# A change to a kernel

A Trainium2 kernel in raw Bass. Each change is traced through the code before it is run; then its result is given, and at the end why.

## The inputs

From the reference program:

~~~python
D_MODEL = 2048
BATCH = 1
SEQ = 256
DEPTH = 2
DEC_BATCH = 8
DEC_SEQ = 4
PAST_LEN = 2048
PAGE_SIZE = 128
HEAD_DIM = 128
H_A = 4
H_B = 4
H_C = 8
D_A = H_A * HEAD_DIM
D_B = H_B * HEAD_DIM
D_C = H_C * HEAD_DIM
D_MIX = D_A + D_B + D_C
D_FF = 4 * D_MODEL
CONV_W = 4
CHUNK = 64
ROPE_BASE = 10000.0
GATE_SOFTCAP = 15.0
NORM_EPS = 1e-6
IN_SPLITS = (D_A, D_A, D_A, D_A, H_A, H_A, D_B, D_B, D_B, D_B, D_C, D_C, D_C, D_C, H_C, H_C)
N_IN = 4 * D_A + 2 * H_A + 4 * D_B + 4 * D_C + 2 * H_C
kernel_name = 'hybrid_mlstm_retention_gdn_decoder_step'
_drawn_inputs = setup_inputs
def setup_inputs(seed: int = 0) -> dict:
    key = jax.random.key(seed)
    ks = jax.random.split(key, 24)
    f32 = jnp.float32
    nrm = lambda k, shape, s: jax.random.normal(k, shape, f32) * s
    gain = lambda k, n: 1.0 + 0.02 * jax.random.normal(k, (DEPTH, n), f32)
    dt = jnp.exp(jax.random.uniform(ks[20], (DEPTH, H_C), f32, math.log(1e-3), math.log(1e-1)))
    gate_bias = jnp.concatenate([
        -1.0 + 0.1 * jax.random.normal(ks[21], (DEPTH, H_A), f32),
        jnp.linspace(3.0, 6.0, H_A, dtype=f32)[None, :] + 0.1 * jax.random.normal(ks[22], (DEPTH, H_A), f32)], axis=-1)
    return {
        'x_prompt': nrm(ks[0], (BATCH, SEQ, D_MODEL), 1.0),
        'x_sample': nrm(ks[1], (DEC_BATCH, DEC_SEQ, D_MODEL), 1.0),
        'state_mlstm_C': nrm(ks[2], (DEPTH, DEC_BATCH, H_A, HEAD_DIM, HEAD_DIM), 0.3),
        'state_mlstm_n': nrm(ks[3], (DEPTH, DEC_BATCH, H_A, HEAD_DIM), 0.3),
        'state_mlstm_m': nrm(ks[4], (DEPTH, DEC_BATCH, H_A), 0.5),
        'state_ret_S': nrm(ks[5], (DEPTH, DEC_BATCH, H_B, HEAD_DIM, HEAD_DIM), 0.5),
        'state_gdn_S': nrm(ks[6], (DEPTH, DEC_BATCH, H_C, HEAD_DIM, HEAD_DIM), 0.1),
        'state_gdn_conv': nrm(ks[7], (DEPTH, DEC_BATCH, CONV_W - 1, 3 * D_C), 1.0),
        'norm_mix_pre': gain(ks[8], D_MODEL),
        'norm_mix_post': gain(ks[9], D_MODEL),
        'norm_mlp_pre': gain(ks[10], D_MODEL),
        'norm_mlp_post': gain(ks[11], D_MODEL),
        'w_in': nrm(ks[12], (DEPTH, D_MODEL, N_IN), D_MODEL ** -0.5),
        'mlstm_gate_bias': gate_bias,
        'gdn_conv_w': nrm(ks[13], (DEPTH, CONV_W, 3 * D_C), CONV_W ** -0.5),
        'gdn_A_log': jnp.log(jax.random.uniform(ks[14], (DEPTH, H_C), f32, 1.0, 16.0)),
        'gdn_dt_bias': dt + jnp.log(-jnp.expm1(-dt)),
        'norm_mlstm': gain(ks[15], D_A),
        'norm_ret': gain(ks[16], D_B),
        'norm_gdn': gain(ks[17], HEAD_DIM),
        'w_out': nrm(ks[18], (DEPTH, D_MIX, D_MODEL), D_MIX ** -0.5),
        'w_up': nrm(ks[19], (DEPTH, D_MODEL, D_FF), D_MODEL ** -0.5),
        'w_down': nrm(ks[23], (DEPTH, D_FF, D_MODEL), D_FF ** -0.5),
    }
def setup_inputs(seed=0):
    import zlib
    import numpy as np
    out = dict(_drawn_inputs(seed))
    spreads = {}
    factors = {'norm_mlp_pre': 2.786,
     'norm_mlp_post': 3.193,
     'norm_mlstm': 28.154,
     'norm_ret': 25.849,
     'norm_gdn': 20.699,
     'norm_mix_post': 2.853}
    for name, (base, spread) in spreads.items():
        noise = np.random.default_rng([zlib.crc32(name.encode()), seed]).standard_normal(out[name].shape)
        drawn = base * np.exp(spread * noise) if base else spread * noise
        out[name] = __import__('jax').numpy.asarray(drawn.astype(out[name].dtype))
    for name, factor in factors.items():
        out[name] = (out[name] * factor).astype(out[name].dtype)
    return out
~~~

## The kernel

This version passes the check below. Parts that the changes do not touch are left out, as marked.

~~~python
from contextlib import ExitStack
import numpy as np
import concourse.bass as bass
from concourse import mybir
F32 = mybir.dt.float32
F32R = mybir.dt.float32r
ACT = mybir.ActivationFunctionType
ALU = mybir.AluOpType
DEPTH = 2
D_MODEL = 2048
D_FF = 4 * D_MODEL
HD = 128
SEQ = 256
NB = 8
DS = 4
NS = NB * DS
T = SEQ + NS
TILES = ((0, 128, 128), (128, 256, 128), (256, 288, 32))
NC_ = D_MODEL // HD
H_C, H_B, H_A = 8, 4, 4
HEADS = H_C + H_B + H_A
SCALE = HD ** -0.5
# ... lines 23 to 29 left out
LEVELS = 5
# ... lines 31 to 34 left out
CB_N = CB_P + NB * (DS + CONVW - 1)
CO = CB_N - (CONVW - 1)
EXT_P = SEQ + 1
EXT = EXT_P + NB * (DS + 1)
AUX_GAIN, AUX_TAP, AUX_STATE = 0, 1, 16
# ... lines 40 to 46 stand in the diff
LAST_SLOTS = {0: 0, 1: 1, 2: 2, 3: 3, 4: 4, 5: 5, 8: 6, 10: 6}
def shape_constants():
# ... lines 49 to 65 left out
    pair = np.zeros((HD, 2), f)
# ... lines 67 to 75 left out
    for h in range(H_B):
        dist = t[None, :] - i[:, None]
        dmat[:, h, :SEQ] = np.where(dist >= 0, np.exp(np.maximum(dist, 0) * lg[h]), 0.0)
        ds = np.arange(NS)[None, :] - np.arange(NS)[:, None]
# ... lines 80 to 98 left out
def build(nc, d):
    with ExitStack() as ctx:
        def sb(name, shape, dt=F32):
            return ctx.enter_context(nc.sbuf_tensor(name, shape, dt))
        sems = {}
        def sem(name):
            if name not in sems:
                sems[name] = ctx.enter_context(nc.semaphore(name))
            return sems[name]
        X = sb("X", [128, NC_, T])
        Y = sb("Y", [128, NC_, T])
# ... lines 110 to 113 left out
        WL = [sb(f"WL{i}", [128, NC_, HD], F32R) for i in range(2)]
# ... lines 115 to 117 left out
        ONES = sb("ONES", [128, HD])
        S, RS = sb("S", [128, T]), sb("RS", [128, T])
        EPSC = sb("EPSC", [128, 1])
# ... lines 121 to 125 left out
        Z = [sb(f"Z{i}", [128, 4, T]) for i in range(2)]
        AUX = [sb(f"AUX{i}", [128, AUXW]) for i in range(2)]
        BC = [sb(f"BC{i}", [128, BCW]) for i in range(2)]
        SIN = sb("SIN", [128, NB, HD])
# ... lines 130 to 145 left out
        XT = scratch([128, T])
        Q2 = scratch([128, T])
        RS4 = scratch([128, HD])
        scratch([128, 64])
        TR = scratch([128, 4, HD])
        V_ = scratch([128, 3, HD])
# ... lines 152 to 154 left out
        DX = scratch([128, T])
        QK2 = scratch([128, 2, T])
        assert ybase[0] <= NC_ * T
        KS4, VS4 = XT[:, 0:HD], XT[:, HD:2 * HD]
        NX, NX_S = DX, Y[:].rearrange("p c t -> p (c t)")[:, dx_at + SEQ:dx_at + SEQ + HD]
        CB = sb("CB", [128, 3, CB_N])
        CB0 = CB[:, :, 0:CONVW - 1]
        AE = sb("AE", [128, 6, CO])
        ACC, EE = AE[:, 0:3], AE[:, 3:6]
        QKG = sb("QKG", [128, 2, T])
        AM = sb("AM", [128, T])
        SC = sb("SC", [128, 416])
        PMS = sb("PMS", [128, T + HD])
        PM, S1 = PMS[:, 0:T], PMS[:, T:T + HD]
        XM, XM_S = PM, PMS[:, SEQ:SEQ + HD]
        RHS = sb("RHS", [128, 2, HD])
        SMALLS = sb("SMALLS", [128, HD])
        SMALL = SMALLS[:, 0:2 * NS].rearrange("p (a b) -> p a b", b=NS)
        SQH, LG, GATE = [sb(n, [128, T]) for n in ("SQH", "LG", "GATE")]
# ... lines 174 to 179 stand in the diff
        ZG, GE, GT, GU = SC[:, 0:T], PM, DX, QKG[:, 0]
        ROWA, ROWB = Z[1][:, 3], yf[:, 1568:1568 + T]
        AR, EM, IR = [Z[1][0:H_A, j] for j in range(3)]
        EXTF, EXTI, EXTM = [yf[0:H_A, j:j + EXT] for j in (2048, 2848, 2848 + EXT)]
        F0, MC = QKG[0:H_A, 1], AM[0:H_A, :]
        UPE = [ACC[:, 0, 0:T], ACC[:, 1, 0:T]]
        UPT = [EE[:, 0, 0:T], EE[:, 1, 0:T]]
        PU = [ctx.enter_context(nc.psum_tensor(f"PU{i}", [128, 512], F32)) for i in range(2)]
        PABCD = ctx.enter_context(nc.psum_tensor("PABCD", [128, 4, 512], F32))
        PE_ = ctx.enter_context(nc.psum_tensor("PE_", [128, 512], F32))
        PF = ctx.enter_context(nc.psum_tensor("PF", [128, 512], F32))
        PA, PB, PC, PD = [PABCD[:, i] for i in range(4)]
# ... lines 192 to 252 left out
        def aux_count(kind, x):
            n, nk, hk, par, pair = x
# ... lines 255 to 260 left out
        def _(sp):
            def load(c, unit):
                k = slice(4 * c, 4 * c + 4)
                src = d["w"][unit, :, k] if isinstance(unit, int) else d["w"][bass.ds(unit, 1), :, k].rearrange("a p k m -> p (a k) m")
# ... lines 265 to 303 left out
                pool.wait_ge(sem("state_in"), 16 * (n + 1))
                pool.wait_ge(sem("state_ready"), n + 1)
# ... lines 306 to 322 left out
                pool.dma_start(d["bc"][l * HEADS + H_C:l * HEADS + H_C + H_B], d["k_rows"]).then_inc(sem("ret_rows_out"), 16)
# ... lines 324 to 361 left out
        def _(pe):
            def mm(out, lhsT, rhs, start=True, stop=True):
                return nc.tensor.matmul(out, lhsT, rhs, start=start, stop=stop, skip_group_check=True)
            def turn(out, in_):
                return nc.tensor.transpose(out, in_, IDENT)
            def unit_part(Q, t, kind, l, x):
# ... lines 368 to 373 left out
                for k in (2 * kk, 2 * kk + 1):
# ... lines 375 to 383 left out
                    last = mm(PU[s % 2][:, 0:T], WL[s % 2][:, k], hi[:, k], False, k == NC_ - 1)
                if kk == 7:
                    last.then_inc(sem("unit_done"), 1)
            def norm_sum(e, c, slot, first=False, last=False):
                pe.wait_ge(sem("squares"), NC_ * e + c + 1)
                mm(PC[:, 0:T], ONES[:], SQ[:, slot], first, last).then_inc(sem("squares_summed"), 1)
# ... lines 390 to 401 stand in the diff
                    pe.wait_ge(*gate("weights", l))
# ... lines 403 to 422 left out
            def linear_head(step, kind, x):
                n, nk, hk, par, pair = x
                mls = kind == "mls"
# ... lines 426 to 429 left out
                    pe.wait_ge(sem("head_done"), n + 1)
                if step == 0 and not mls:
                    pe.wait_ge(sem("z_ready"), 4 * n + 4)
                    pe.wait_ge(sem("state_ready"), n + 1)
                    mm(PC[:, 0:T], con["c_rot"][:], z[:, 0])
                    mm(PD[:, 0:T], con["c_rot"][:], z[:, 1]).then_inc(sem("ret_rotated"), 1)
                if step == 2:
                    if mls:
                        pe.wait_ge(sem("z_ready"), 4 * n + 4)
                    else:
                        pe.wait_ge(sem("ret_qk"), 3 * (nk + 1))
                    pe.wait_ge(sem("state_ready"), n + 1)
                    pe.wait_ge(sem("k_spread"), n + 1)
                    pe.wait_ge(sem(f"{kind}_v_spread"), nk + 1)
                    for dst, src, spread in ((PA, k, KS4), (PB, v, VS4)):
                        for j in range(2):
                            turn(dst[:, j * HD:(j + 1) * HD], src[:, j * HD:(j + 1) * HD])
                        last = turn(dst[:, SEQ:SEQ + HD], spread)
                    last.then_inc(sem("kv_turned"), 1)
# ... lines 449 to 455 left out
                    pe.wait_ge(sem("state_in"), 16 * (n + 1))
# ... lines 457 to 461 left out
                    i.then_inc(sem("state_read"), 1)
# ... lines 463 to 487 left out
                pe.wait_ge(sem("head_squares"), n + 1)
# ... lines 489 to 496 left out
            def gdn_front(t, x):
                n, nk, hk, par, pair = x
                for c, slot in ((0, 20), (1, 24)):
                    if t == slot:
# ... lines 501 to 503 left out
                        mm(PE_[:, 0:T], ONES[:], EE[:, c, 0:T]).then_inc(sem("gdn_sums"), 1)
            def gdn_head(t, x):
                n, nk, hk, par, pair = x
# ... lines 507 to 523 stand in the diff
                        i = mm(PC[:, a:b], kt, k[:, a:b])
                    i.then_inc(sem("gdn_kk"), 1)
                    pe.wait_ge(sem("head_done"), n + 1)
# ... lines 527 to 532 stand in the diff
                        i = turn(PD[:, j * HD:(j + 1) * HD], src)
                    i.then_inc(sem("gdn_root_turned"), 1)
                if t == ROOT_SLOT + 1:
# ... lines 536 to 538 left out
                    i.then_inc(sem("gdn_root_square"), 1)
                if t == ROOT_SLOT + 2:
# ... lines 541 to 552 stand in the diff
                        else:
                            pe.wait_ge(sem("gdn_inverse"), LEVELS * nk + lev)
# ... lines 555 to 591 stand in the diff
                    pe.wait_ge(sem("gdn_probs"), 2 * (nk + 1))
                    mm(PF[:, 0:HD], U_[:, 0], SC[:, 0:HD], False, False)
                    mm(PF[:, HD:SEQ], S1, QKG[:, 0, HD:SEQ], False, False)
# ... lines 595 to 603 stand in the diff
                if kind == "gdn":
                    gdn_head(t, x)
                elif kind in ("ret", "mls"):
                    for step, slot in (LAST_SLOTS if last else LINEAR_SLOTS).items():
# ... lines 608 to 611 left out
            def quad(Q, kind, l, x, front=None, last_head=None):
                for t in range(SLOTS):
# ... lines 614 to 616 left out
                    if last_head:
                        mixer(t, "mls", l, last_head, last=True)
                    if front:
                        gdn_front(t, front)
            pe.sem_inc(sem("unit_done"), 2)
# ... lines 622 to 628 stand in the diff
            def fn(out, in_, f=ACT.Copy, **kw):
                return nc.scalar.activation(out, in_, f, **kw)
# ... lines 631 to 637 left out
            def prenorm(l, e, gain):
# ... lines 639 to 642 left out
                for i in range(NC_ + 3):
                    c = i
                    if c < NC_:
                        if e == 0 and c % 4 == 0:
                            act.wait_ge(sem(f"x_in{c // 4}"), 16)
                        if c % 2 == 0:
                            act.wait_ge(sem("x_updated"), 16 * l + 4 * e + c // 2 + 1)
# ... lines 650 to 676 stand in the diff
                    act.wait_ge(sem("gate_in"), 16 * 4 * (l + 1))
                    fn(GP[:, 1:2], GP[:, 1:2], ACT.Exp).then_inc(gate("rate", 0)[0], 1)
                if t == 17:
                    act.wait_ge(*gate("biased", l))
                    fn(GE[0:64], ZG[0:64], ACT.Exp, scale=2.0 / SOFTCAP).then_inc(gate("tanh_exp", 0)[0], 1)
                    fn(GE[64:96], ZG[64:96], ACT.Copy, scale=0.0, bias=1.0).then_inc(gate("idle_rows", 0)[0], 1)
                    fn(GE[96:128], ZG[96:128], ACT.Exp, scale=-1.0).then_inc(gate("beta_exp", 0)[0], 1)
# ... lines 684 to 700 left out
            def store_prompt_state(n):
                act.wait_ge(sem("state_kept"), n + 1)
                act.dma_start(d["sout"][bass.ds(n, 1), :, 0:HD].rearrange("a p e -> p (a e)"), SOUT[:]).then_inc(sem("prompt_out"), 16)
            def spread(out, a, name):
                fn(out.rearrange("p (r t) -> p r t", t=NS), a[:, SEQ:T].unsqueeze(1).to_broadcast([128, 4, NS])).then_inc(sem(name), 1)
            def gate_exp(n, par):
                act.wait_ge(sem("z_ready"), 4 * n + 4)
                fn(GATE[:], Z[par][:, 3], ACT.Exp, scale=-1.0).then_inc(sem("gate_exp"), 1)
            def gate_log(n):
                act.wait_ge(sem("gate_sum"), n + 1)
                fn(LG[:], GATE[:], ACT.Ln).then_inc(sem("gate_log"), 1)
            def head_scale(n):
                act.wait_ge(sem("head_sums"), n + 1)
                fn(SQH[:], PF[:, 0:T], ACT.Ln, scale=1.0 / HD, bias=EPSC[:, 0:1]).then_inc(sem("head_log"), 1)
                act.wait_ge(sem("scale_log"), n + 1)
                fn(GATE[:], LG[:], ACT.Exp, scale=-1.0).then_inc(sem("head_scale"), 1)
            def linear_head(step, kind, x):
                n, nk, hk, par, pair = x
                mls = kind == "mls"
# ... lines 720 to 735 left out
                    act.wait_ge(sem("kv_turned"), n + 1)
# ... lines 737 to 756 left out
                    fn(SQH[:], HHD[:], ACT.Square).then_inc(sem("head_squares"), 1)
                if step == 8:
                    head_scale(n)
            def gdn_front(t, x):
                n, nk, hk, par, pair = x
                z = Z[par]
                for c in range(3):
                    first = CONV_SLOTS[c]
                    if t == first:
                        act.wait_ge(sem("z_ready"), 4 * n + c + 1)
                        if c == 0:
                            act.wait_ge(sem(f"aux_in{par}"), aux_count("gdn", x))
# ... lines 769 to 781 left out
                    if t == first + 7 and c < 2:
                        act.wait_ge(sem("gdn_qkv"), 6 * nk + 2 * c + 2)
                        fn(EE[:, c, 0:T], z[:, c], ACT.Square).then_inc(sem("gdn_squares"), 1)
                for c, slot in ((0, 21), (1, 25)):
                    if t == slot:
                        act.wait_ge(sem("gdn_sums"), 2 * nk + c + 1)
# ... lines 788 to 793 stand in the diff
                    fn(CNEW[:, :, 0:3], CB[:, :, SEQ:SEQ + 3]).then_inc(sem("cnew_ready"), 1)
                    cs = CB[:, :, CB_P:CB_N].rearrange("p c (b w) -> p c b w", b=NB)
                    for c in range(3):
                        fn(CNEW[:, c, 3:].rearrange("p (b w) -> p b w", b=NB), cs[:, c, :, DS:]).then_inc(sem("cnew_ready"), 1)
                if t == 31:
                    act.wait_ge(sem("cnew_ready"), 4 * (nk + 1))
                    act.dma_start(d["cnew"][bass.ds(nk, 1)].rearrange("a p w -> p (a w)"),
                                  CNEW[:].rearrange("p c w -> p (c w)")).then_inc(sem("cnew_out"), 16)
# ... lines 802 to 809 stand in the diff
                    fn(DX, DX, ACT.Exp, scale=-1.0).then_inc(sem("gdn_decay"), 1)
                    act.wait_ge(sem("gdn_dx2"), 3 * (nk + 1))
                    fn(SC[:, 0:T], SC[:, 0:T], ACT.Exp).then_inc(sem("gdn_decay2"), 1)
                if t == 5:
                    act.wait_ge(sem("kv_turned"), n + 1)
                    act.wait_ge(sem("gdn_cur"), 3 * (nk + 1))
                for j, (a, b, m) in enumerate(TILES):
                    if t == 5 + j:
                        fn(KW[:, j], PA[:, j * HD:(j + 1) * HD], scale=CUR[:, j, 2:3]).then_inc(sem("gdn_kept"), 1)
                        fn(V_[:, j], PB[:, j * HD:(j + 1) * HD], scale=CUR[:, j, 1:2]).then_inc(sem("gdn_kept"), 1)
                if t == ROOT_SLOT:
                    act.wait_ge(sem("gdn_root_turned"), nk + 1)
# ... lines 822 to 843 stand in the diff
                    act.wait_ge(sem("gdn_u1"), nk + 1)
# ... lines 845 to 852 stand in the diff
                if kind == "gdn":
                    gdn_head(t, x)
                elif kind in ("ret", "mls"):
                    for step, slot in (LAST_SLOTS if last else LINEAR_SLOTS).items():
# ... lines 857 to 860 left out
            def quad(Q, kind, l, x, front=None, last_head=None):
                for t in range(SLOTS):
# ... lines 863 to 868 left out
                    if kind in ("out", "down_last") and c == 7:
                        output_squares(t, kind, l, x)
                    if kind in ("up", "up_first") and c == 7:
                        act.wait_ge(sem("up_relu"), up_units(l, x, s) + 1)
                        fn(UPT[s % 2], UPE[s % 2], ACT.Square).then_inc(sem("up_square"), 1)
# ... lines 874 to 883 stand in the diff
            walk(act, lambda l: prenorm(l, 0, NG0), quad, after_out, after_mlp)
# ... lines 885 to 888 left out
        def _(dve):
            tt, ts, stt = nc.vector.tensor_tensor, nc.vector.tensor_scalar, nc.vector.scalar_tensor_tensor
# ... lines 891 to 905 left out
                    dve.wait_ge(sem("rs_ready"), e + 1)
# ... lines 907 to 911 left out
            def gates(t, l):
# ... lines 913 to 918 left out
                    dve.wait_ge(sem("s_ready"), 2 * l + 1)
# ... lines 920 to 996 left out
                if t == 31:
                    dve.wait_ge(*gate("turned", l))
                    for dst, src in ((COLA, PE_), (COLB, PF)):
                        nc.vector.tensor_copy(dst[:, 0:2].rearrange("p a b -> p (a b)"), src[:, 0:SEQ]).then_inc(gate("cols", 0)[0], 1)
                        nc.vector.tensor_copy(dst[0:NS, 2], src[0:NS, SEQ:SEQ + HD]).then_inc(gate("cols", 0)[0], 1)
                    for dst, src, c in ((COLA, PE_, 32), (COLB, PF, 64)):
                        for r in range(1, 4):
                            nc.vector.tensor_copy(dst[NS * r:NS * r + NS, 2, c:c + 32], src[0:NS, SEQ + c:SEQ + c + 32])\
                                .then_inc(gate("cols", 0)[0], 1)
# ... lines 1006 to 1015 stand in the diff
                y = YY
                if silu:
                    tt(HHD[:], YY, Z[par][:, 3], ALU.mult).then_inc(sem("y_gated"), 1)
                    y = HHD
                return y
            def store_u(n, l, c, y):
                ts(UH[:, c].rearrange("p a t -> p (a t)"), y[:], 1.0, None, ALU.mult).then_inc(sem("uh_head"), 1)
                dve.wait_ge(sem("uh_head"), n + 1)
                tt(UL[:, c].rearrange("p a t -> p (a t)"), y[:], UH[:, c].rearrange("p a t -> p (a t)").bitcast(F32), ALU.subtract)\
                    .then_inc(sem("ul_ready"), 1)
                dve.wait_ge(sem("ul_ready"), l * (NC_ * MLP_Q) + n + 1)
                dve.sem_inc(sem("head_done"), 1)
            def add_state(n):
                dve.wait_ge(sem("sample_state"), n + 1)
                dve.wait_ge(sem("state_decayed"), n + 1)
                dve.wait_ge(sem("state_kept"), n + 1)
                dec = CDEC.rearrange("p (r b) e -> p r (b e)", b=2)
                tt(dec, dec, PABCD[:, :, 0:2 * HD], ALU.add).then_inc(sem("state_ready"), 1)
            def chunk_of(kind, hk):
                base = {"gdn": 0, "ret": H_C, "mls": H_C + H_B}[kind]
                return bass.ds(base + hk, 1)
            def linear_head(step, kind, l, x):
                n, nk, hk, par, pair = x
                mls = kind == "mls"
                z, bc, aux = Z[par], BC[par], AUX[par]
# ... lines 1041 to 1087 left out
                if step == 3:
                    dve.wait_ge(sem(f"{kind}_out"), nk + 1)
                    if mls:
# ... lines 1091 to 1103 left out
                        tt(NOUT[:, 1:], NOUT[:, 1:], PD[:, HD + 1:HD + 1 + NB], ALU.add).then_inc(sem("mls_nout"), 1)
                        nc.vector.tensor_copy(NOUT[:, 0:1], PD[:, HD:HD + 1]).then_inc(sem("mls_nout"), 1)
                    else:
                        nc.vector.tensor_copy(YY, PF[:, 0:T]).then_inc(sem("ret_kept_out"), 1)
                if step == 4 and not mls:
# ... lines 1109 to 1115 stand in the diff
                if step == 10:
                    add_state(n)
            def silu_count(l, kind, hk):
                return l * (H_C + H_B) + (H_C if kind == "ret" else 0) + hk + 1
            def gdn_head(t, l, x):
                n, nk, hk, par, pair = x
                bc = BC[par]
# ... lines 1123 to 1128 left out
                    dve.wait_ge(sem(f"bc_in{par}"), aux_count("gdn", x))
# ... lines 1130 to 1134 left out
                if t == 3:
# ... lines 1136 to 1142 left out
                    tt(NX, EYES[:], XM, ALU.subtract).then_inc(sem("gdn_root"), 1)
                    dve.wait_ge(sem("scores"), n + 1)
                    dve.wait_ge(sem("gdn_decay2"), nk + 1)
                    stt(SC[:, 0:SEQ], PF[:, 0:SEQ], SCALE, SC[:, 0:SEQ], ALU.mult, ALU.mult).then_inc(sem("gdn_scores"), 1)
                    stt(SC[:, SEQ:T], PF[:, SEQ:T], SCALE, SC[:, SEQ:T], ALU.mult, ALU.mult).then_inc(sem("gdn_scores"), 1)
# ... lines 1148 to 1156 stand in the diff
                    tt(sc, sc, con["c_causal"][:].unsqueeze(1).to_broadcast([128, 2, HD]), ALU.mult).then_inc(sem("gdn_probs"), 1)
                    tt(SC[:, SEQ:T], SC[:, SEQ:T], con["c_causal_s"][:], ALU.mult).then_inc(sem("gdn_probs"), 1)
                if INVERSE_SLOT <= t < INVERSE_SLOT + 2 * LEVELS:
                    lev, second = divmod(t - INVERSE_SLOT, 2)
                    mask = con["c_levels"]
                    if not second:
                        dve.wait_ge(sem("gdn_P"), LEVELS * nk + lev + 1)
                        tt(PM[:, 0:SEQ].rearrange("p (a b) -> p a b", a=2), PD[:, 0:SEQ].rearrange("p (a b) -> p a b", a=2),
# ... lines 1165 to 1179 stand in the diff
                if t == 23:
                    dve.wait_ge(sem("gdn_ks"), nk + 1)
                    stt(RHS[:, 0], PB[:, HD:2 * HD], CUR[:, 1, 1:2], V_[:, 1], ALU.mult, ALU.subtract).then_inc(sem("gdn_rhs"), 1)
                if t == 26:
                    dve.wait_ge(sem("prompt_state"), n + 1)
                    dve.wait_ge(sem("gdn_s1_kept"), nk + 1)
                    dve.wait_ge(sem("prompt_out"), 16 * (n + 1))
# ... lines 1187 to 1197 stand in the diff
                for c in range(3):
                    first = CONV_SLOTS[c]
                    taps = TAPS_A_SLOT[c]
                    if first < t <= first + CONVW // taps:
# ... lines 1202 to 1215 left out
                        tt(z[:, c, 0:SEQ], ACC[:, c, 0:SEQ], EE[:, c, 0:SEQ], ALU.mult).then_inc(sem("gdn_qkv"), 1)
                        tt(z[:, c, SEQ:T].rearrange("p (b t) -> p b t", b=NB), samples(ACC, c), samples(EE, c), ALU.mult)\
                            .then_inc(sem("gdn_qkv"), 1)
# ... lines 1219 to 1221 left out
                        tt(QK2[:, c], z[:, c], EE[:, c, 0:T], ALU.mult).then_inc(sem("gdn_qk"), 1)
# ... lines 1223 to 1225 left out
            def evac(Q, s, kind, l, x):
# ... lines 1227 to 1230 left out
                        dve.wait_ge(sem("s_ready"), 2 * l + 1)
                    par = 0 if kind == "first" else 1 - x[3]
                    i = tt(Z[par][:, s], psum, S[:], ALU.mult)
                    i.then_inc(sem("z_ready"), 1)
                    dve.wait_ge(sem("z_ready"), z_before(Q, kind, l, x) + s + 1)
# ... lines 1236 to 1238 left out
                        dve.wait_ge(sem("s_ready"), 2 * l + 2)
# ... lines 1240 to 1244 left out
                        dve.wait_ge(sem("state_ready"), (l + 1) * HEADS + 1)
# ... lines 1246 to 1248 left out
                else:
                    c = bass.ds(4 * x[1] + s, 1)
                    yc = Y[:, c].rearrange("p a t -> p (a t)")
                    if kind == "down0":
                        ts(yc, psum, 1.0, None, ALU.mult).then_inc(sem("y_added"), 1)
                    else:
# ... lines 1255 to 1260 stand in the diff
                u = up_units(l, x, s)
                dve.wait_ge(sem("up_square"), u + 1)
                c = bass.ds(4 * x[1] + s, 1)
# ... lines 1264 to 1276 left out
            def quad(Q, kind, l, x, front=None, last_head=None):
                for t in range(SLOTS):
                    mixer(t, kind, l, x)
                    if last_head:
                        mixer(t, "mls", l, last_head, last=True)
                    if t % 2:
                        lo_part(Q, t // 2 + 4)
                    if front:
# ... lines 1285 to 1290 stand in the diff
                for g in range(8):
# ... lines 1292 to 1295 left out
            def after_mlp(l):
# ... lines 1297 to 1299 left out
                dve.sem_inc(sem("layer_free"), 1)
            for a, v in ((ONES, 1.0), (EPSC, EPS), (ROWA, 0.0), (CB0, 0.0), (CUR, 0.0), (COLA, 0.0), (COLB, 0.0), (SMALLS, 0.0), (PMS, 0.0)):
                nc.vector.memset(a if a is CB0 else a[:], v).then_inc(sem("constants_set"), 1)
            dve.wait_ge(sem("constants_set"), 9)
            dve.sem_inc(sem("ones_set"), 1)
# ... lines 1305 to 1310 stand in the diff
            walk(dve, lambda l: prenorm_lo(l, 0, NG0), quad, after_out, after_mlp)
def kernel(**inputs):
# ... lines 1313 to 1315 left out
    D = DEPTH
# ... lines 1317 to 1388 left out
    d["bc"] = nc.dram_tensor("gate_rows", (D * HEADS, BCW), F32, kind="Internal").ap()
# ... lines 1390 to 1401 left out
~~~

## The check

Each version is built for the chip and then run in the instruction-level simulator with its race detector on. The run must end, and the outputs must be finite and agree with the reference within bounds. A version can fail by a data race, a semaphore race, a deadlock, NaN or inf, wrong values, a read of memory that it has not written, or a refusal by the build. The simulator fills memory that was never written with NaN and refuses most reads of bytes that still belong to an earlier tile.

## Change 1, to the kernel above

~~~diff
--- before.py
+++ after.py
@@ -40,7 +40,7 @@
 AUXW = AUX_STATE + T
 CONVS = 3 * NB * (CONVW - 1)
 BCW = 2 * T + NS
-ROOT_SLOT, INVERSE_SLOT = 5, 9
+ROOT_SLOT, INVERSE_SLOT, READ_SLOT = 5, 8, 10
 CONV_SLOTS = (8, 16, 24)
 EXP_AFTER, LOG_AFTER, TAPS_A_SLOT = (4, 4, 3), (5, 5, 4), (1, 1, 2)
 LINEAR_SLOTS = {0: 1, 1: 2, 2: 4, 3: 6, 4: 8, 5: 9, 8: 12, 10: 15}
@@ -174,6 +174,7 @@
         HHD, YY = AM, PM
         LW = EE.rearrange("p a b -> p (a b)")[:, 0:416]
         SQ = AE[:].rearrange("p a b -> p (a b)")[:, 0:4 * T].rearrange("p (a b) -> p a b", b=T)
+        SQSUM = AE[:].rearrange("p a b -> p (a b)")[:, 4 * T:5 * T]
         GWf = Y[:].rearrange("p c t -> p (c t)")[:, 0:NC_ * HD].rearrange("p (c m) -> p c m", m=HD)
         RESETS = Y[:].rearrange("p c t -> p (c t)")[:, 2560:2560 + T]
         yf = Y[:].rearrange("p c t -> p (c t)")
@@ -390,12 +391,12 @@
             def norm_part(t, kind, l, x):
                 if kind in ("first", "up_first") and t < 8:
                     for c in (2 * t, 2 * t + 1):
-                        norm_sum(4 * l + (2 if kind == "up_first" else 0), c, c % 4, c == 0, c == NC_ - 1)
-                if kind in ("out", "down_last") and t % 8 == 3:
-                    first = isinstance(x[1], int)
-                    units = {0: (), 1: (), 2: (0, 1), 3: (2,)}[t // 8] if first else (t // 8 - 1,)
-                    for s in units:
-                        norm_sum(4 * l + (1 if kind == "out" else 3), 4 * x[1] + s, s % 4, first and s == 0)
+                        norm_sum(2 * l + (1 if kind == "up_first" else 0), c, c % 4, c == 0, c == NC_ - 1)
+            def output_sum(e):
+                pe.wait_ge(sem("output_squares"), NC_ * (e + 1))
+                pe.wait_ge(sem("squares_added"), (NC_ - 2) * (e + 1) + 1)
+                mm(PC[:, 0:T], ONES[:], SQSUM, True, False)
+                mm(PC[:, 0:T], ONES[:], SQ[:, 3], False, True).then_inc(sem("output_summed"), 1)
             def gates(t, l):
                 if t == 8:
                     pe.wait_ge(sem("constants_in"), 16 * len(con))
@@ -507,17 +508,7 @@
                 v = Z[par][:, 2]
                 if t == 2:
                     pe.wait_ge(sem("gdn_qk"), 2 * (nk + 1))
-                    pe.wait_ge(sem("gdn_qkv"), 6 * (nk + 1))
-                    pe.wait_ge(sem("state_ready"), n + 1)
                     pe.wait_ge(sem("k_spread"), n + 1)
-                    pe.wait_ge(sem("z_ready"), 4 * n + 4)
-                    k, zf = QK2[:, 1], Z[par][:].rearrange("p c t -> p (c t)")
-                    for dst, src, spread in ((PA, k, KS4), (PB, v, zf[:, 2 * T + SEQ:2 * T + SEQ + HD])):
-                        for j in range(2):
-                            turn(dst[:, j * HD:(j + 1) * HD], src[:, j * HD:(j + 1) * HD])
-                        last = turn(dst[:, SEQ:SEQ + HD], spread)
-                    last.then_inc(sem("kv_turned"), 1)
-                if t == 3:
                     q, k = QK2[:, 0], QK2[:, 1]
                     stationary = (k[:, 0:HD], k[:, HD:SEQ], KS4)
                     for (a, b, m), kt in zip(TILES, stationary):
@@ -527,6 +518,16 @@
                     for (a, b, m), kt in zip(TILES, stationary):
                         i = mm(PF[:, a:b], kt, q[:, a:b])
                     i.then_inc(sem("scores"), 1)
+                if t == 4:
+                    pe.wait_ge(sem("gdn_qkv"), 6 * (nk + 1))
+                    pe.wait_ge(sem("state_ready"), n + 1)
+                    pe.wait_ge(sem("gdn_v_spread"), nk + 1)
+                    k = QK2[:, 1]
+                    for dst, src, spread in ((PA, k, KS4), (PB, v, VS4)):
+                        for j in range(2):
+                            turn(dst[:, j * HD:(j + 1) * HD], src[:, j * HD:(j + 1) * HD])
+                        last = turn(dst[:, SEQ:SEQ + HD], spread)
+                    last.then_inc(sem("kv_turned"), 1)
                 if t == ROOT_SLOT:
                     pe.wait_ge(sem("gdn_root"), 2 * (nk + 1))
                     for j, src in enumerate((XM[:, 0:HD], XM[:, HD:SEQ], XM_S)):
@@ -541,12 +542,11 @@
                     pe.wait_ge(sem("gdn_root_sum"), nk + 1)
                     for j in range(2):
                         c = slice(j * HD, (j + 1) * HD)
-                        mm(PE_[:, 2 * j * HD:(2 * j + 1) * HD], Q2[:, c], NX[:, c])
-                        mm(PE_[:, (2 * j + 1) * HD:(2 * j + 2) * HD], NX[:, c], Q2[:, c])
+                        mm(PE_[:, c], NX[:, c], Q2[:, c])
                     mm(PC[:, T:T + NS], NX_S, Q2[:, SEQ:T]).then_inc(sem("gdn_root_inverse"), 1)
                 if INVERSE_SLOT <= t < INVERSE_SLOT + 2 * LEVELS:
                     lev, second = divmod(t - INVERSE_SLOT, 2)
-                    R, TT = [TR[:, 1], TR[:, 3]], [TR[:, 0], TR[:, 2]]
+                    R, TT = [TR[:, 0], TR[:, 1]], [TR[:, 2], TR[:, 3]]
                     if not second:
                         if lev == 0:
                             pe.wait_ge(sem("gdn_root_inverse_kept"), 2 * (nk + 1))
@@ -555,37 +555,43 @@
                         for j in range(2):
                             i = mm(PD[:, j * HD:(j + 1) * HD], AM[:, j * HD:(j + 1) * HD], R[j])
                         i.then_inc(sem("gdn_P"), 1)
+                        for j in range(2):
+                            i = turn(PE_[:, SEQ + j * HD:SEQ + (j + 1) * HD], R[j])
+                        i.then_inc(sem("gdn_turned"), 1)
                     else:
                         pe.wait_ge(sem("gdn_Pm"), LEVELS * nk + lev + 1)
+                        pe.wait_ge(sem("gdn_turned_kept"), LEVELS * nk + lev + 1)
                         for j in range(2):
-                            p = PM[:, j * HD:(j + 1) * HD]
-                            if lev < LEVELS - 1:
-                                mm(PE_[:, 2 * j * HD:(2 * j + 1) * HD], p, TT[j])
-                            i = mm(PE_[:, (2 * j + 1) * HD:(2 * j + 2) * HD], TT[j], p)
+                            i = mm(PE_[:, j * HD:(j + 1) * HD], TT[j], PM[:, j * HD:(j + 1) * HD])
                         i.then_inc(sem("gdn_TR"), 1)
                 if t == 19:
                     pe.wait_ge(sem("gdn_inverse"), LEVELS * (nk + 1))
                     pe.wait_ge(sem("gdn_kept"), 6 * (nk + 1))
-                    mm(PA[:, 0:HD], TR[:, 1], V_[:, 0]).then_inc(sem("gdn_u0"), 1)
-                    pe.wait_ge(sem("gdn_qkg"), 2 * (nk + 1))
-                    pe.wait_ge(sem("state_in"), 16 * (n + 1))
-                    for b in range(NB):
-                        out = PF[:, SEQ + DS * b:SEQ + DS * b + 2 * NS].rearrange("p (a c) -> p a c", c=NS)[:, :, 0:DS]
-                        i = mm(out, SIN[:, b], QKG[:, :, SEQ + DS * b:SEQ + DS * b + DS], b == 0, False)
-                    i.then_inc(sem("state_read"), 1)
+                    mm(PA[:, 0:HD], TR[:, 0], V_[:, 0]).then_inc(sem("gdn_u0"), 1)
+                if READ_SLOT <= t < READ_SLOT + NB:
+                    b = t - READ_SLOT
+                    if b == 0:
+                        pe.wait_ge(sem("gdn_scores"), 2 * (nk + 1))
+                        pe.wait_ge(sem("gdn_qkg"), 2 * (nk + 1))
+                        pe.wait_ge(sem("state_in"), 16 * (n + 1))
+                    out = PF[:, SEQ + DS * b:SEQ + DS * b + 2 * NS].rearrange("p (a c) -> p a c", c=NS)[:, :, 0:DS]
+                    i = mm(out, SIN[:, b], QKG[:, :, SEQ + DS * b:SEQ + DS * b + DS], b == 0, False)
+                    if b == NB - 1:
+                        i.then_inc(sem("state_read"), 1)
+                if t == 18:
+                    pe.wait_ge(sem("gdn_ks_kept"), nk + 1)
+                    turn(PC[:, 0:HD], SMALLS[:]).then_inc(sem("gdn_ks_turned"), 1)
                 if t == 20:
                     pe.wait_ge(sem("gdn_u0_kept"), nk + 1)
                     mm(PB[:, 0:HD], KW[:, 0], U_[:, 0]).then_inc(sem("gdn_s1"), 1)
-                    pe.wait_ge(sem("gdn_ks_kept"), nk + 1)
-                    turn(PC[:, 0:HD], SMALLS[:]).then_inc(sem("gdn_ks_turned"), 1)
+                    pe.wait_ge(sem("gdn_rhs_s"), nk + 1)
+                    mm(PC[:, HD:2 * HD], RS4, RHS[:, 1]).then_inc(sem("gdn_us"), 1)
                 if t == 22:
                     pe.wait_ge(sem("gdn_s1_kept"), nk + 1)
-                    pe.wait_ge(sem("gdn_rhs_s"), nk + 1)
                     mm(PB[:, HD:2 * HD], QKG[:, 1, HD:SEQ], S1).then_inc(sem("gdn_ks"), 1)
-                    mm(PC[:, HD:2 * HD], RS4, RHS[:, 1]).then_inc(sem("gdn_us"), 1)
                 if t == 24:
                     pe.wait_ge(sem("gdn_rhs"), nk + 1)
-                    mm(PA[:, HD:2 * HD], TR[:, 3], RHS[:, 0]).then_inc(sem("gdn_u1"), 1)
+                    mm(PA[:, HD:2 * HD], TR[:, 1], RHS[:, 0]).then_inc(sem("gdn_u1"), 1)
                 if t == 26:
                     pe.wait_ge(sem("gdn_u1_kept"), nk + 1)
                     mm(PB[:, 2 * HD:3 * HD], KW[:, 1], U_[:, 1]).then_inc(sem("prompt_state"), 1)
@@ -595,9 +601,10 @@
                     mm(PF[:, HD:SEQ], U_[:, 1], SC[:, HD:SEQ], False, False)
                     pe.wait_ge(sem("sample_values"), n + 1)
                     mm(PF[:, SEQ:T], U_[:, 2], SC[:, SEQ:T], False, True).then_inc(sem("gdn_out"), 1)
-                if t == 29:
+                if t == 28:
+                    pe.wait_ge(sem("gdn_head"), nk + 1)
                     head_sums(n)
-                if t == 28:
+                if t == 27:
                     pe.wait_ge(sem("state_kept"), n + 1)
                     sample_state(n)
             def mixer(t, kind, l, x, last=False):
@@ -622,7 +629,7 @@
             pe.sem_inc(sem("psum_read"), 2)
             pe.wait_ge(sem("ones_set"), 1)
             walk(pe, None, quad,
-                 lambda l: norm_sum(4 * l + 1, NC_ - 1, 3, last=True), lambda l: norm_sum(4 * l + 3, NC_ - 1, 3, last=True))
+                 lambda l: output_sum(2 * l), lambda l: output_sum(2 * l + 1))
         @block.scalar
         def _(act):
             act.preload_act_table_set("natural_log_exp_and_others")
@@ -650,27 +657,27 @@
                         fn(HH[:, c], X[:, c], scale=gain[:, c:c + 1]).then_inc(sem("hh_ready"), 1)
                     c = i - 3
                     if c >= 4:
-                        act.wait_ge(sem("squares_summed"), NC_ * (4 * l + e) + c - 3)
+                        act.wait_ge(sem("squares_summed"), NC_ * (2 * l + e // 2) + c - 3)
                     if c >= 0:
                         fn(SQ[:, c % 4], X[:, c], ACT.Square).then_inc(sem("squares"), 1)
-                norm_scale(4 * l + e, S, "s_ready")
+                norm_scale("squares_summed", NC_ * (2 * l + e // 2 + 1), S, "s_ready")
             def output_squares(t, kind, l, x):
                 s = t // 8
                 c = 4 * x[1] + s
-                e = 4 * l + (1 if kind == "out" else 3)
+                e = 2 * l + (0 if kind == "out" else 1)
                 if not isinstance(x[1], int):
-                    act.wait_ge(sem("squares_summed"), NC_ * e + c - 3)
+                    act.wait_ge(sem("squares_added"), (NC_ - 2) * e + c - 3)
                 if kind == "out":
                     act.wait_ge(sem("y_ready"), l * NC_ + c + 1)
                 else:
                     act.wait_ge(sem("y_added"), (l * MLP_Q + x[0]) * NC_ + c + 1)
                 act.sem_inc(sem("act_passes"), 1)
-                fn(SQ[:, s:s + 1].rearrange("p a t -> p (a t)"), Y[:, bass.ds(c, 1)].rearrange("p a t -> p (a t)"), ACT.Square)\
-                    .then_inc(sem("squares"), 1)
-            def norm_scale(e, dst, name):
-                act.wait_ge(sem("squares_summed"), NC_ * (e + 1))
-                fn(dst[:], PC[:, 0:T], ACT.Ln, scale=1.0 / D_MODEL, bias=EPSC[:, 0:1]).then_inc(sem("norm_log"), 1)
-                act.wait_ge(sem("norm_log"), e + 1)
+                dst = SQSUM if isinstance(c, int) and c == 0 else SQ[:, s]
+                fn(dst, Y[:, bass.ds(c, 1)].rearrange("p a t -> p (a t)"), ACT.Square).then_inc(sem("output_squares"), 1)
+            def norm_scale(summed, count, dst, name):
+                act.wait_ge(sem(summed), count)
+                fn(dst[:], PC[:, 0:T], ACT.Ln, scale=1.0 / D_MODEL, bias=EPSC[:, 0:1]).then_inc(sem(f"{name}_log"), 1)
+                act.wait_ge(sem(f"{name}_log"), count // NC_ if summed == "squares_summed" else count)
                 fn(dst[:], dst[:], ACT.Exp, scale=-0.5).then_inc(sem(name), 1)
             def gates(t, l):
                 if t == 14:
@@ -788,6 +795,9 @@
                         fn(EE[:, c, 0:T], PE_[:, 0:T], ACT.Ln, bias=EPSC[:, 0:1]).then_inc(sem("gdn_l2_log"), 1)
                         act.wait_ge(sem("gdn_l2_log"), 2 * nk + c + 1)
                         fn(EE[:, c, 0:T], EE[:, c, 0:T], ACT.Exp, scale=-0.5).then_inc(sem("gdn_l2"), 1)
+                if t == 28:
+                    act.wait_ge(sem("gdn_qk"), 2 * (nk + 1))
+                    spread(KS4, QK2[:, 1], "k_spread")
                 if t == 30:
                     act.wait_ge(sem("cnew_out"), 16 * (nk + 1))
                     act.wait_ge(sem("gdn_conv_in"), 9 * (nk + 1))
@@ -802,8 +812,8 @@
             def gdn_head(t, x):
                 n, nk, hk, par, pair = x
                 if t == 0:
-                    act.wait_ge(sem("gdn_qk"), 2 * (nk + 1))
-                    spread(KS4, QK2[:, 1], "k_spread")
+                    act.wait_ge(sem("gdn_qkv"), 6 * (nk + 1))
+                    spread(VS4, Z[par][:, 2], "gdn_v_spread")
                 if t == 1:
                     act.wait_ge(sem(f"bc_in{par}"), aux_count("gdn", x))
                     act.wait_ge(sem("gdn_dx"), 3 * (nk + 1))
@@ -822,22 +832,26 @@
                     fn(XT, PD[:, 0:T]).then_inc(sem("gdn_root_kept"), 1)
                 if t == ROOT_SLOT + 2:
                     act.wait_ge(sem("gdn_root_inverse"), nk + 1)
-                    fn(TR.rearrange("p a b -> p (a b)"), PE_[:]).then_inc(sem("gdn_root_inverse_kept"), 1)
+                    fn(TR[:, 0:2].rearrange("p a b -> p (a b)"), PE_[:, 0:SEQ]).then_inc(sem("gdn_root_inverse_kept"), 1)
                     fn(RS4.rearrange("p (r t) -> p r t", t=NS), PC[:, T:T + NS].unsqueeze(1).to_broadcast([128, 4, NS]))\
                         .then_inc(sem("gdn_root_inverse_kept"), 1)
+                if INVERSE_SLOT <= t < INVERSE_SLOT + 2 * LEVELS and (t - INVERSE_SLOT) % 2 == 0:
+                    act.wait_ge(sem("gdn_turned"), LEVELS * nk + (t - INVERSE_SLOT) // 2 + 1)
+                    fn(TR[:, 2:4].rearrange("p a b -> p (a b)"), PE_[:, SEQ:2 * SEQ]).then_inc(sem("gdn_turned_kept"), 1)
                 if t == 6:
                     gate_exp(n, par)
-                if t == 8:
+                if t == 9:
                     gate_log(n)
+                if t == 18:
+                    act.wait_ge(sem("state_read"), n + 1)
+                    fn(SMALL[:, 0], PF[:, T:T + NS]).then_inc(sem("gdn_ks_kept"), 1)
                 if t == 19:
                     act.wait_ge(sem("gdn_u0"), nk + 1)
                     fn(U_[:, 0], PA[:, 0:HD]).then_inc(sem("gdn_u0_kept"), 1)
-                    act.wait_ge(sem("state_read"), n + 1)
-                    fn(SMALL[:, 0], PF[:, T:T + NS]).then_inc(sem("gdn_ks_kept"), 1)
                 if t == 20:
                     act.wait_ge(sem("gdn_s1"), nk + 1)
                     fn(S1, PB[:, 0:HD]).then_inc(sem("gdn_s1_kept"), 1)
-                if t == 22:
+                if t == 21:
                     act.wait_ge(sem("gdn_us"), nk + 1)
                     fn(U_[:, 2], PC[:, HD:2 * HD], scale=-1.0).then_inc(sem("sample_values"), 1)
                 if t == 24:
@@ -845,8 +859,8 @@
                     fn(U_[:, 1], PA[:, HD:2 * HD], scale=-1.0).then_inc(sem("gdn_u1_kept"), 1)
                 if t == 27:
                     store_prompt_state(n)
-                    act.wait_ge(sem("gdn_head"), nk + 1)
-                    fn(SQH[:], HHD[:], ACT.Square).then_inc(sem("head_squares"), 1)
+                    act.wait_ge(sem("gdn_out"), nk + 1)
+                    fn(SQH[:], PF[:, 0:T], ACT.Square).then_inc(sem("head_squares"), 1)
                 if t == 29:
                     head_scale(n)
             def mixer(t, kind, l, x, last=False):
@@ -874,10 +888,10 @@
                     if t % 2:
                         hi_part(Q, (t + 1) // 2 + 4)
             def after_out(l):
-                norm_scale(4 * l + 1, RS, "rs_ready")
+                norm_scale("output_summed", 2 * l + 1, RS, "rs_ready")
                 prenorm(l, 2, NG[:, 1])
             def after_mlp(l):
-                norm_scale(4 * l + 3, RS, "rs_ready")
+                norm_scale("output_summed", 2 * l + 2, RS, "rs_ready")
             act.wait_ge(sem("ones_set"), 1)
             for p in range(5):
                 hi_part(0, p)
@@ -1006,10 +1020,11 @@
             def cap_gate(n):
                 dve.wait_ge(sem("gate_exp"), n + 1)
                 ts(GATE[:], GATE[:], CAP, 1.0, ALU.min, ALU.add).then_inc(sem("gate_sum"), 1)
-            def finish(n, par, silu):
+            def finish_log(n):
                 dve.wait_ge(sem("head_log"), n + 1)
                 dve.wait_ge(sem("gate_log"), n + 1)
                 stt(LG[:], SQH[:], 0.5, LG[:], ALU.mult, ALU.add).then_inc(sem("scale_log"), 1)
+            def finish_rest(n, par, silu):
                 dve.wait_ge(sem("head_scale"), n + 1)
                 stt(YY, HHD[:], AUX[par][:, AUX_GAIN:AUX_GAIN + 1], GATE[:], ALU.mult, ALU.mult).then_inc(sem("y_head"), 1)
                 dve.wait_ge(sem("y_head"), n + 1)
@@ -1109,7 +1124,8 @@
                     dve.wait_ge(sem("ret_centered"), nk + 1)
                     nc.vector.tensor_copy(HHD[:], PC[:, 0:T]).then_inc(sem("ret_head"), 1)
                 if step == 8:
-                    y = finish(n, par, not mls)
+                    finish_log(n)
+                    y = finish_rest(n, par, not mls)
                     if not mls:
                         dve.wait_ge(sem("y_gated"), silu_count(l, kind, hk))
                     store_u(n, l, chunk_of(kind, hk), y)
@@ -1148,9 +1164,6 @@
                 if t == ROOT_SLOT + 1:
                     dve.wait_ge(sem("gdn_root_square"), nk + 1)
                     tt(Q2, PD[:, 0:T], EYES[:], ALU.add).then_inc(sem("gdn_root_sum"), 1)
-                if t == 18:
-                    stt(QKG[:, 0], QK2[:, 0], SCALE, bc[:, T:2 * T], ALU.mult, ALU.mult).then_inc(sem("gdn_qkg"), 1)
-                    tt(QKG[:, 1], QK2[:, 1], bc[:, T:2 * T], ALU.mult).then_inc(sem("gdn_qkg"), 1)
                 if t == 19:
                     dve.wait_ge(sem("gdn_scores"), 2 * (nk + 1))
                     sc = SC[:, 0:SEQ].rearrange("p (a b) -> p a b", a=2)
@@ -1165,15 +1178,14 @@
                            mask[:, lev].unsqueeze(1).to_broadcast([128, 2, HD]), ALU.mult).then_inc(sem("gdn_Pm"), 1)
                     else:
                         dve.wait_ge(sem("gdn_TR"), LEVELS * nk + lev + 1)
-                        pe4 = PE_[:].rearrange("p (a b) -> p a b", a=4)
+                        r = TR[:, 0:2].rearrange("p a b -> p (a b)")
                         if lev:
                             dve.wait_ge(sem("gdn_inverse"), LEVELS * nk + lev)
-                        tt(TR[:, 1::2], TR[:, 1::2], pe4[:, 1::2], ALU.subtract).then_inc(sem("gdn_inverse"), 1)
-                        if lev < LEVELS - 1:
-                            if lev:
-                                dve.wait_ge(sem("gdn_inverse_n"), (LEVELS - 1) * nk + lev)
-                            tt(TR[:, 0::2], TR[:, 0::2], pe4[:, 0::2], ALU.subtract).then_inc(sem("gdn_inverse_n"), 1)
-                if t == 21:
+                        tt(r, r, PE_[:, 0:SEQ], ALU.subtract).then_inc(sem("gdn_inverse"), 1)
+                if t == 8:
+                    stt(QKG[:, 0], QK2[:, 0], SCALE, bc[:, T:2 * T], ALU.mult, ALU.mult).then_inc(sem("gdn_qkg"), 1)
+                    tt(QKG[:, 1], QK2[:, 1], bc[:, T:2 * T], ALU.mult).then_inc(sem("gdn_qkg"), 1)
+                if t == 19:
                     dve.wait_ge(sem("gdn_ks_turned"), nk + 1)
                     dve.wait_ge(sem("gdn_kept"), 6 * (nk + 1))
                     stt(RHS[:, 1], PC[:, 0:HD], CUR[:, 2, 1:2], V_[:, 2], ALU.mult, ALU.subtract).then_inc(sem("gdn_rhs_s"), 1)
@@ -1187,11 +1199,15 @@
                     stt(SOUT[:], S1, bc[:, T + SEQ - 1:T + SEQ], PB[:, 2 * HD:3 * HD], ALU.mult, ALU.add).then_inc(sem("state_kept"), 1)
                     dve.wait_ge(sem("gdn_out"), nk + 1)
                     nc.vector.tensor_copy(HHD[:], PF[:, 0:T]).then_inc(sem("gdn_head"), 1)
+                if t == 29:
+                    add_state(n)
                 if t == 30:
-                    add_state(n)
-                    y = finish(n, par, True)
-                    dve.wait_ge(sem("y_gated"), silu_count(l, "gdn", hk))
-                    store_u(n, l, chunk_of("gdn", hk), y)
+                    finish_log(n)
+            def gdn_tail(l, x):
+                n, nk, hk, par, pair = x
+                y = finish_rest(n, par, True)
+                dve.wait_ge(sem("y_gated"), silu_count(l, "gdn", hk))
+                store_u(n, l, chunk_of("gdn", hk), y)
             def gdn_front(t, x):
                 n, nk, hk, par, pair = x
                 aux, z = AUX[par], Z[par]
@@ -1255,6 +1271,17 @@
                         tt(yc, yc, psum, ALU.add).then_inc(sem("y_added"), 1)
                     dve.wait_ge(sem("y_added"), (l * MLP_Q + x[0]) * NC_ + 4 * x[1] + s + 1)
                 dve.sem_inc(sem("psum_read"), 1)
+                if kind in ("out", "down_last"):
+                    add_square(kind, l, x, s)
+            def add_square(kind, l, x, s):
+                c = 4 * x[1] + s - 1
+                if isinstance(c, int) and c < 1:
+                    return
+                e = 2 * l + (0 if kind == "out" else 1)
+                dve.wait_ge(sem("output_squares"), NC_ * e + c + 1)
+                if not isinstance(c, int) or c > 1:
+                    dve.wait_ge(sem("squares_added"), (NC_ - 2) * e + c)
+                tt(SQSUM, SQSUM, SQ[:, (s - 1) % 4], ALU.add).then_inc(sem("squares_added"), 1)
             def z_before(Q, kind, l, x):
                 return l * (4 * HEADS) if kind == "first" else 4 * (x[0] + 1)
             def store_up(l, x, s):
@@ -1285,6 +1312,8 @@
                         gdn_front(t, front)
                     if t % 8 == 7:
                         evac(Q, t // 8, kind, l, x)
+                        if kind == "gdn" and t == 31:
+                            gdn_tail(l, x)
                         if kind in ("up", "up_first"):
                             store_up(l, x, t // 8)
             def after_out(l):
@@ -1305,6 +1334,7 @@
             dve.sem_inc(sem("layer_free"), 1)
             dve.sem_inc(sem("state_ready"), 1)
             dve.sem_inc(sem("head_done"), 1)
+            dve.sem_inc(sem("squares_added"), 1)
             dve.sem_inc(sem("x_updated"), 8)
             for p in range(4):
                 lo_part(0, p)
~~~

### Trace

1. Hunks in order.
 - Slots: INVERSE_SLOT 9 to 8, READ_SLOT 10 added.
 - SQSUM: a view of AE, columns 4T to 5T.
 - PE norm: the output sums become one `output_sum` into PC, using `output_squares`, `squares_added` and `output_summed`.
 - PE `gdn_head`: kk and scores (PC, PF) move to t==2, the k and v turns (PA, PB) to t==4. TR is re-laid with R in 0:2 and its transpose in 2:4. State reads are spread over slots 10 to 17. `sample_state` moves to 27, `head_sums` to 28.
 - ACT: new norm counts; KS4 spread in `gdn_front` at 28; VS4 spread at 0; transposes kept from PE_; squares read PF.
 - DVE: `finish` is split; qkg at 8; sample rhs at 19; `add_state` at 29; `gdn_tail` after evac at 31; `add_square`.

2. Does SQSUM fit? The AE shape is [128, 6, CO]. CO's base CB_P is not printed. If it is SEQ+3, CB_N is 315, CO is 312 and AE holds 1872 columns against 5T = 1440. It overlaps LW and UPT in EE. The output squares wait on `y_ready` or `y_added`, counted after those uses in DVE program flow, and SQ[3] already shared that area. No printed conflict.

3. Do the new counts balance? `squares_added` is seeded with 1. `add_square` handles c = 1 to 14, which is NC_-2 = 14 adds.
 - First trip, e=0: c=1 waits `output_squares` >= 2, so c=0 (in SQSUM) and c=1 are present; the count becomes 2. c=2 waits for 2, giving 3.
 - Middle: square c=7 into SQ[3] waits `squares_added` >= 4, that is adds 1 to 3, so the old c=3 has been consumed.
 - Last: `output_sum` waits 14(e+1)+1 = 15, then adds SQ[3], which holds c=15.
 - The next writer of SQ is ACT, after `norm_scale` waited for `output_summed`. For prenorm, `2*l + e // 2` matches the PE's `2*l + (1 if up_first)`. These counts balance.

4. Is the inverse still right? The root gives `mm(PE_[:, c], NX[:, c], Q2[:, c])`, the old R blocks. Per level, `mm(..., TT[j], PM...)` computes TT.T @ PM, with TT the transpose of R, so R·PM as before. PE waits for `gdn_turned_kept` before writing PE_[:, 0:SEQ], so it does not meet ACT's read of that bank; the next level's turn follows `gdn_inverse`, so it does not meet DVE's read. Slots 8 to 17 hold all five levels. Front's PE_ use at 20 follows the `gdn_inverse` wait at 19. Sound.

5. State reads: b=0 starts the PF bank after `gdn_scores` 2(nk+1); b=1 to 7 use start False and land on cleared or accumulating columns. QKG is ready from t=8 and counted. SMALLS: ACT at 18, turn at 18, rhs at 19, us at 20, kept at 21, each with its semaphore. Closed.

6. KS4 and VS4 sit in XT. KS4 for the next head is written at slot 28 by ACT, after ACT waited for the previous `kv_turned` and `gdn_root_inverse`, so XT's old readers are finished. VS4 at t=0 is counted by `gdn_v_spread`. The XT write at slot 5 follows `kv_turned` on ACT. XT's offset against the gate rows is in left-out lines.

7. The moved kk matmul. Removed from before it: waits on `gdn_qkv`, `state_ready` and `z_ready`. Remaining at t==2: `gdn_qk` 2*(nk+1) and `k_spread` n+1, then `mm(PC[:, a:b], kt, k[:, a:b])`; only afterwards `pe.wait_ge(sem("head_done"), n + 1)`. Who last read PC? `add_state` of the previous head at DVE t=29: `tt(dec, dec, PABCD[:, :, 0:2 * HD], ALU.add)`, which covers PC columns 0:256 and increments `state_ready`. Does `k_spread` order that? ACT's spread at 28 waits only for `gdn_qk`, whose DVE slot is left out. If that is before 29 (its l2 factor is made by ACT at slot 25), `gdn_qk` does not cover `add_state`. `state_ready` is now first waited for at t==4. `psum_read` for the next quad's first unit reaches back only to the buffer's earlier evacuation. The weight-part waits in `unit_part` are left out; with one part per two slots, t=2 would need DVE's part from t=27, still before 29. So PE may overwrite PC while DVE reads it, unless an unseen wait orders them.

8. The moved head squares. Before: ACT waited for `gdn_head`, then squared HHD in SBUF. Now ACT at 27 has `act.wait_ge(sem("gdn_out"), nk + 1)` and `fn(SQH[:], PF[:, 0:T], ACT.Square)`. DVE at 26 waits for the same `gdn_out` and runs `tensor_copy(HHD[:], PF[:, 0:T])`. ACT's preceding `store_prompt_state` waits for `state_kept`, which DVE raises just before its copy, not after it. So both engines are released to read all 128 partitions of PF, one bank, with no order between them. The Trainium skill's PSUM page states that ScalarE-read against VectorE-read on one bank and quadrant raises a collision and corrupts the reads, with reads against reads included. PE's own PF overwrite at 28 waits for both `gdn_head` and `head_squares`; that side is closed.

9. Deadlock? DVE at 30 needs `head_log` (ACT 29), which needs `head_sums` (PE 28), which needs `gdn_head` (DVE 26) and `head_squares` (ACT 27). ACT 28 needs `gdn_qk` from the front. PE at t=2 waits for `head_done` from DVE's tail at the previous 31, which needs the previous quad's `unit_done`, already issued. No cycle is seen.

10. Weighing. Values and counts hold. Two accesses lack an order: ACT and DVE both reading PF after `gdn_out`, and the early PC write against `add_state`. PF is met first, inside the first gdn head; PC follows at the second head. Whether the simulator flags two reads, and whether left-out waits order PC, remains open. The forecast is a race.

Verdict before the run: it fails with a data race (chance of passing: 35 in 100).

### Result

The version failed with a data race.

~~~text
PsumBankConflict: PSUM bank conflict (core 0): Activation READ(PF) and the earlier DVE READ(PF) both use PSUM bank 7, partitions 0-31, and nothing orders them: the earlier instruction is DVE instruction #192 and engine Activation is only synchronized with DVE instructions through #191.
Prior Instruction I-11034 : DVE TensorCopy wait:S[gdn_out]>=R[DVE_tmp_10785] out=[dt.float32@AM_set:[[288, 128], [1, 288]]] in=[dt.float32@PF_set:[[512, 128], [1, 288]]]  update:S[gdn_head]++1
Current Instruction I-7928 : ACT Activation wait:S[gdn_out]>=R[Activation_tmp_7729] out=[dt.float32@SQH_set:[[288, 128], [1, 288]]] in=[dt.float32@PF_set:[[512, 128], [1, 288]], 0, 1, 0] func=ActivationFunctionType.Square  update:S[head_squares]++1
~~~

## Trying a fix

Step 8 found it: ACT's Square, released by `gdn_out`, and DVE's copy #192 both read PF in bank 7, while ACT knows DVE only through #191. The repair waits for `gdn_head`. Step 7 found the same slip on PC, so `state_ready` returns ahead of kk.

~~~diff
--- before.py
+++ after.py
@@ -509,4 +509,5 @@
                 if t == 2:
                     pe.wait_ge(sem("gdn_qk"), 2 * (nk + 1))
+                    pe.wait_ge(sem("state_ready"), n + 1)
                     pe.wait_ge(sem("k_spread"), n + 1)
                     q, k = QK2[:, 0], QK2[:, 1]
@@ -860,5 +861,5 @@
                 if t == 27:
                     store_prompt_state(n)
-                    act.wait_ge(sem("gdn_out"), nk + 1)
+                    act.wait_ge(sem("gdn_head"), nk + 1)
                     fn(SQH[:], PF[:, 0:T], ACT.Square).then_inc(sem("head_squares"), 1)
                 if t == 29:
~~~

`gdn_head` rises when DVE's copy completes, so the Square starts after it, and it still reads PF. `state_ready` at n + 1 is the previous head's `add_state`, or the seed for the first head, so kk at slot 2 follows that read without a cycle. Both counts are the ones used before the change. The remaining risk is another fault hidden behind the first, in the scratch reuse of XT or SQSUM, whose offsets or users are partly left out. Chance of passing: 77 in 100.

The patched version failed with a data race.

~~~text
RaceCondition: Single-core race (core 0)
READ(GATE) without proper synchronization with prior op WRITE(GATE) which is Activation instruction #659, but this READ is only synchronized with Activation instructions through #657.
Prior Instruction I-8624 : ACT Activation wait:S[z_ready]>=R[Activation_tmp_8621] out=[dt.float32@GATE_set:[[288, 128], [1, 288]]] in=[dt.float32@Z0_set+864:[[1152, 128], [1, 288]], 0, -1, 0] func=ActivationFunctionType.Exp  update:S[gate_exp]++1
[cut]
~~~

### A second try, on top of the first

The PF conflict is gone, and a fault that it hid now shows. The prior write, ACT #659, is `gate_exp`: Exp with scale -1 from Z0 at 864 = 3T into GATE, behind `z_ready` only. The message is cut before the reader, which is likely `finish_rest` on DVE. The change split `finish` and put `gdn_tail` behind `evac` at slot 31, so DVE raises the next head's last `z_ready` before its tail reads GATE. Between gdn heads ACT's `kv_turned` wait at slot 5 carries PE's `head_done` and covers that read. A linear head likely calls `gate_exp` sooner, so the first head after the gdn heads meets the race. The repair must order the new GATE after the old tail. Waiting for `head_done` inside `gate_exp` covers every caller and leaves the tail after `evac`.

~~~diff
--- before.py
+++ after.py
@@ -713,4 +713,5 @@
                 fn(out.rearrange("p (r t) -> p r t", t=NS), a[:, SEQ:T].unsqueeze(1).to_broadcast([128, 4, NS])).then_inc(sem(name), 1)
             def gate_exp(n, par):
+                act.wait_ge(sem("head_done"), n + 1)
                 act.wait_ge(sem("z_ready"), 4 * n + 4)
                 fn(GATE[:], Z[par][:, 3], ACT.Exp, scale=-1.0).then_inc(sem("gate_exp"), 1)
~~~

`head_done` starts at 1 and gains one per `store_u`, after the tail has read GATE, so n + 1 means the previous head is finished. The next increment depends on this same `gate_exp`, so the count stays exact. The previous tail needs only ACT's slot 29 and a unit already fed, so no cycle appears. An ACT write before `gate_exp`, or a left-out load that leaned on `z_ready` covering the tail, could still race. Chance of passing: 77 in 100.

The patched version passed the check.

The run confirms that the two PF reads and the `GATE` pair are ordered, by a real cure (not run on a chip). The Square gives up its overlap with DVE's copy, and kk any head start that it had on `add_state`. For gdn heads the new `head_done` wait adds nothing beyond `kv_turned`. The `state_ready` line was not tested alone. The reader and the early linear call were guesses at left-out lines; so was "needs only ACT's slot 29", since `lo_part` precedes the tail in slot 31.

## Why change 1 failed

The Trainium skill's PSUM page gives the first rule: two engines may not use one bank and quadrant together, reads against reads included. Before the change ACT waited for `gdn_head` and squared `HHD` in SBUF, so it never met the copy in PF.

The second rule is that a wait covers only what its producer had finished, or had itself waited for, before raising it. Before the change `finish` ran at slot 30, ahead of the `evac` at slot 31, so `z_ready` also vouched for the read of `GATE`.

On a chip the page measured this pairing of reads raising `PSUM_COLLISION` and returning wrong read data when the streams overlap; this kernel was not run there.

The trace in hindsight. Step 8 decided the first failure, and the result settles step 10's doubt whether two reads are flagged. Step 10's count of two unordered pairs leaves out `GATE`, whose read `gdn_tail` moved behind the evac that raises `z_ready`; the run after the first try fits that pair, though its reader is not shown. Step 2 rested on a guessed CB_P, steps 6 and 7 on left-out lines.

Step 7's pair, the PC write at t==2 against `add_state`, is named by neither message. The patched version orders it with `pe.wait_ge(sem("state_ready"), n + 1)` before those matmuls. Whether left-out waits already ordered that pair was not tested.

To carry over. When a change moves an engine's operand from an SBUF copy to the PSUM original, check which semaphore orders it against the engine still making that copy; a shared producer wait releases both, and reads by two engines of one bank and quadrant collide when they overlap in time. When it moves work behind an increment, check every wait that relied on that increment to cover the work.
